# A change to a kernel

A Trainium2 kernel in raw Bass. Each change is traced through the code before it is run; then its result is given, and at the end why.

## The inputs

From the reference program:

~~~python
D_MODEL = 1024
BATCH = 1
SEQ = 256
DEPTH = 2
MIX_WIDTH = D_MODEL
HEAD_DIM = 64
ATTN_WIDTH = D_MODEL // 2
N_Q_HEADS = ATTN_WIDTH // HEAD_DIM
N_KV_HEADS = N_Q_HEADS // 4
KV_WIDTH = N_KV_HEADS * HEAD_DIM
WINDOW = 128
BLOCK = 128
ROPE_THETA = 500000.0
ROPE_DIM = HEAD_DIM // 4
CONV_WIDTH = D_MODEL // 4
CONV_K = 3
POOL_WIDTH = D_MODEL // 4
POOL_WINDOWS = (2, 4, 8, 16)
POOL_GROUP = POOL_WIDTH // len(POOL_WINDOWS)
IN_WIDTH = ATTN_WIDTH + 2 * KV_WIDTH + 3 * CONV_WIDTH + POOL_WIDTH
IN_SPLITS = (ATTN_WIDTH,
             ATTN_WIDTH + KV_WIDTH,
             ATTN_WIDTH + 2 * KV_WIDTH,
             ATTN_WIDTH + 2 * KV_WIDTH + CONV_WIDTH,
             ATTN_WIDTH + 2 * KV_WIDTH + 2 * CONV_WIDTH,
             ATTN_WIDTH + 2 * KV_WIDTH + 3 * CONV_WIDTH)
PEER_HEADS = 8
PEER_NKEYS = 128
PEER_EXPERTS = PEER_NKEYS * PEER_NKEYS
PEER_QDIM = 256
PEER_TOPK = 16
PEER_CHUNK = 128
EPS = 1e-6
MASK_VALUE = -1e30
RMS_EPS = 1e-6
Q_BLOCK = 128
def setup_inputs(seed=0):
    out = dict(first_inputs(seed))
    for name, value in second_inputs(seed + 1).items():
        if name != "x":
            out[name + "_2"] = value
    return out
def setup_inputs(seed=0):
    import zlib
    import numpy as np
    out = dict(_drawn_inputs(seed))
    spreads = {}
    factors = {'norm1_g': 3.192,
     'norm2_g': 20.043,
     'q_norm_g': 8.0,
     'k_norm_g': 8.0,
     'attn_sink': 8.0,
     'mla_q_norm_2': 5.907,
     'mla_kv_norm_2': 2.963,
     'pool_scale': 2.942,
     'rel_bias_2': 3.349,
     'norm_mix_post_2': 6.021,
     'norm_mlp_pre_2': 5.667,
     'norm_mlp_post_2': 6.268,
     'diff_lambda_2': 6.849,
     'diff_subln_2': 8.0}
    for name, (base, spread) in spreads.items():
        noise = np.random.default_rng([zlib.crc32(name.encode()), seed]).standard_normal(out[name].shape)
        drawn = base * np.exp(spread * noise) if base else spread * noise
        out[name] = __import__('jax').numpy.asarray(drawn.astype(out[name].dtype))
    for name, factor in factors.items():
        out[name] = (out[name] * factor).astype(out[name].dtype)
    return out
~~~

## The kernel

This version passes the check below. Parts that the changes do not touch are left out, as marked.

~~~python
from contextlib import ExitStack
import numpy as np
import concourse.bass as bass
from concourse import mybir
F32 = mybir.dt.float32
F32R = mybir.dt.float32r
I32 = mybir.dt.int32
U32 = mybir.dt.uint32
ALU = mybir.AluOpType
ACT = mybir.ActivationFunctionType
X = mybir.AxisListType.X
P = 128
D = 1024
S = 256
T = S // P
KD = D // P
DEPTH = 2
EPS = 1e-6
NEG = -1e30
HD = 64
QW, KVW, CW, PW = 512, 128, 256, 256
QKH = (QW + KVW) // HD
PH, PK = 8, 16
NKEYS = 128
PLACES = 2
HALVES = ((0, 0), (0, 1), (1, 0))
TOKG = 4
STEP = 8
POOLQ = 2
DH, MH, LH = 4, 4, 8
NOPE, ROPE2, VD = 64, 32, 64
LQ = NOPE + ROPE2
QR, KVR = 256, 128
FF = 4096
NB = 3
BW = 512
BUCKETS = 32
GC = D // 512
TWO_PI_HI = 6.28125
TWO_PI_MID = 0.0019340515136718750
TWO_PI_LO = 2 * np.pi - TWO_PI_HI - TWO_PI_MID
ARENA = 39424
N_CONSTS = 7
ROUND_MAGIC = 1.5 * 2 ** 23
class Ring:
    def __init__(self, full, free, uses, per_full=1):
        self.full, self.free, self.per_full = full, free, per_full
        self.at, self.per, self.base = {}, {}, {}
        n, base = len(full), 0
        for block, names in uses.items():
            assert len(names) % n == 0, (block, len(names), n)
            self.base[block], self.per[block] = base, len(names) // n
            base += DEPTH * self.per[block]
            for i, name in enumerate(names):
                self.at[block, name] = (i % n, i // n)
    def buf(self, block, name):
        return self.at[block, name][0]
    def count(self, block, l, name):
        return self.base[block] + l * self.per[block] + self.at[block, name][1] + 1
    def free_at(self, block, l, name):
        return self.free[self.buf(block, name)], self.count(block, l, name)
    def full_at(self, block, l, name, more=0):
        return self.full[self.buf(block, name)], (self.count(block, l, name) + more) * self.per_full
    def emptied_at(self, block, l, name):
        return self.free[self.buf(block, name)], self.count(block, l, name) + 1
    def full_sem(self, block, name):
        return self.full[self.buf(block, name)]
    def free_sem(self, block, name):
        return self.free[self.buf(block, name)]
class Signal:
    def __init__(self, sem, a=0, b=0, step=1, primed=0):
        self.sem, self.step, self.primed = sem, step, primed
        self.per = {"a": a, "b": b}
        self.base = {"a": 0, "b": DEPTH * a}
    def at(self, block, l, k):
        return self.sem, (self.base[block] + l * self.per[block] + k) * self.step + self.primed
    def two_before(self, block, l, k):
        return self.sem, self.base[block] + l * self.per[block] + k
class Region:
    def __init__(self, tensor, start=0):
        self.t, self.at = tensor, start
    def take(self, *shape):
        n = int(np.prod(shape))
        v = self.t[:, self.at:self.at + n]
        self.at += n
        if len(shape) == 2:
            v = v.rearrange("p (a b) -> p a b", a=shape[0])
        elif len(shape) == 3:
            v = v.rearrange("p (a b c) -> p a b c", a=shape[0], b=shape[1])
        elif len(shape) == 4:
            v = v.rearrange("p (a b c d) -> p a b c d", a=shape[0], b=shape[1], c=shape[2])
        return v
def spread(ap, axis, n):
    v = ap.unsqueeze(axis)
    shape = list(v.shape)
    shape[axis] = n
    return v.broadcast_to(shape)
SLABS = {
# ... lines 99 to 104 left out
ACCS = {
# ... lines 106 to 110 left out
         + [f"up{i}" for i in range(8)] + ["dn0", "dn1"],
}
TURNS = {
    "a": [f"h1_{i}" for i in range(4)] + ["keys", "q0", "q1", "k"] + [f"pv{g}" for g in range(4)]
         + ["mix0", "mix1"] + [f"h2_{i}" for i in range(4)] + ["pairs0", "pairs1"],
    "b": [f"h_{i}" for i in range(4)] + [f"pv{g}" for g in range(4)] + ["cq", "ckv", "pv4", "pv5"]
         + [f"qm{i}" for i in range(4)] + [f"km{i}" for i in range(4)] + [f"pv{g}" for g in range(6, 10)]
         + [f"bt{i}" for i in range(6)] + [f"mx_{i}" for i in range(4)] + [f"hm_{i}" for i in range(4)],
}
PROBS = {
    "a": [f"pt{g}_{i}" for g in range(4) for i in range(2)],
    "b": [f"pt{g}_{i}" for g in range(10) for i in range(2)],
}
SLAB_ENDS = {
    "a": {},
    "b": {"misc": "misc1", "uq": "uq1", "ukv": "ukv1", "br0": "br0_1", "br1": "br1_1", "br2": "br2_1", "dn7": "dn1"},
}
def two_blocks(nc, io, out):
    ctx = ExitStack()
    with ctx:
        def sem(name):
            return ctx.enter_context(nc.semaphore(name))
        def sb(name, shape, dt=F32):
            return ctx.enter_context(nc.sbuf_tensor(name, shape, dt))
        acc = ctx.enter_context(nc.psum_tensor("acc", [P, 2, 4, S], F32))
        prob_ps = ctx.enter_context(nc.psum_tensor("prob_ps", [P, 2, 512], F32))
        turn_ps = ctx.enter_context(nc.psum_tensor("turn_ps", [P, 2, 512], F32))
        y_ps = acc[:].rearrange("p b (n x) s -> p b n (x s)", n=2)
        slabs = Ring([sem("slab_full0"), sem("slab_full1")], [None, None], SLABS, per_full=32)
        accs = Ring([sem("acc_full0"), sem("acc_full1")], [sem("acc_free0"), sem("acc_free1")], ACCS)
        turns = Ring([sem("turn_full0"), sem("turn_full1")], [sem("turn_free0"), sem("turn_free1")], TURNS)
# ... lines 142 to 176 left out
        wt_ready = Signal(sem("wt_ready"), a=NKEYS)
        v_used = Signal(sem("v_used"), a=NKEYS)
        u_in = [Signal(sem(f"u_in{q}"), a=NKEYS // PLACES, step=16) for q in range(PLACES)]
        v_in = [Signal(sem(f"v_in{q}"), a=NKEYS // PLACES, step=16) for q in range(PLACES)]
        y_full = Signal(sem("y_full"), a=1)
        layer_done = Signal(sem("layer_done"), a=1, b=1)
        down_used = Signal(sem("down_used"), b=8)
        lam_dot = Signal(sem("lam_dot"), b=1)
        lam_exp = Signal(sem("lam_exp"), b=1)
        relu_done = Signal(sem("relu_done"), b=8)
        u_ready = Signal(sem("u_ready"), b=8)
        t5_in = sem("t5_in")
        t5_row = sem("t5_row")
        t5_kept = sem("t5_kept")
        t5_out = sem("t5_out")
        t5_skew = sem("t5_skew")
        t5_flip = sem("t5_flip")
        t5_done = sem("t5_done")
        stored = sem("stored")
        passed = {e: sem(f"passed_{e}") for e in ("sp", "pe", "dve", "pool")}
# ... lines 197 to 200 left out
        with ExitStack() as first:
            arena, slab, hT = (first.enter_context(nc.sbuf_tensor(n, shape, F32)) for n, shape in
                               (("arena", [P, ARENA]), ("slab", [P, 2, 4096]), ("hT", [P, KD, S])))
        with ExitStack() as second:
            def half(name, shape, dt=F32R):
                return second.enter_context(nc.sbuf_tensor(name, shape, dt))
# ... lines 207 to 243 left out
        G = Region(arena).take(NKEYS, S)
# ... lines 245 to 288 left out
        assert rc.at <= ARENA, rc.at
        rd = Region(arena)
        bn = rd.take(T, D)
        wpre, wpost, wmpre, wmpost = rd.take(D), rd.take(D), rd.take(D), rd.take(D)
        subln = rd.take(P)
        cqg, ckvg = rd.take(QR), rd.take(KVR)
        dlam = rd.take(4, HD)
        bias = rd.take(8, T, S)
        causal = rd.take(T, S)
        qk4 = Region(arena, rd.at)
        dqT, dkT, mqT, mkT = (rd.take(4, S) for _ in range(4))
        qmT, kmT = qk4.take(LH, S), qk4.take(LH, S)
        dv, mv = rd.take(T, 512), rd.take(T, 512)
        cc = rd.take(T, 416)
        g_at = rd.at
        gates = rd.take(T, NB * D)
        uT_at = g_at
        q_at = rd.at
        qn = rd.take(T, LH * LQ)
        kv = rd.take(T, LH * 128)
        kf = rd.take(T, LH * LQ)
        brT = Region(arena, q_at).take(12, S)
        uT = Region(arena, uT_at).take(FF // P, S)
        ob = rd.take(T, NB * BW)
        smb = rd.take(2, 4, S)
        pTb = rd.take(2, 4, 2, P)
        bt = rd.take(T, 512)
        bt2 = rd.take(T, 256)
        cqT, ckvT = rd.take(2, S), rd.take(S)
        assert rd.at <= ARENA, rd.at
        skewed = Region(arena, q_at).take(8, T, S)
        flip = Region(arena, g_at).take(P)
        onehot = Region(arena, g_at + 128).take(512)
        relb = Region(arena, g_at + 640).take(8)
        t5row = Region(arena, g_at + 704).take(512)
        t5_dram = nc.dram_tensor("t5_rows", [8, 512], F32).ap()
        def qpair(t, j):
            return z[:, t, j * P:j * P + P]
        def acc_nat(b, n=512):
            return acc[:, b].rearrange("p (t x) s -> p t (x s)", t=2)[:, :, 0:n]
        def t5_bank(h):
            return acc[:, h % 2, 0:2].rearrange("p x s -> p (x s)")
        def turn_blocks(b):
            return turn_ps[:, b].rearrange("p (k s) -> p k s", k=2)
# ... lines 333 to 354 left out
        def sm_of(block):
            return sm if block == "a" else smb
        def pT_of(block):
            return pT if block == "a" else pTb
        def slab_at(name, block):
            return slab[:, slabs.buf(block, name), :]
        def wait_slab_free(sp, block, l, i):
            names = SLABS[block]
            if i >= 2:
                lay, prev, blk = l, names[i - 2], block
            elif block == "a":
                return
            else:
                return
            if prev.startswith("dn") and prev not in SLAB_ENDS[blk]:
                sp.wait_ge(*down_used.at(blk, lay, int(prev[2:]) + 1))
            else:
                sp.wait_ge(*accs.full_at(blk, lay, SLAB_ENDS[blk].get(prev, prev)))
            sp.sem_inc(passed["sp"], 1)
        def load_halves(sp, block, name, halves):
            for dst, src in halves:
                sp.dma_start(dst, src).then_inc(slabs.full_sem(block, name), 16)
        def columns(block, name, w, n0, n):
            dst = slab_at(name, block).rearrange("p (k n) -> p k n", k=KD)[:, :, 0:n]
            src = w.rearrange("(k p) n -> p k n", p=P)[:, :, n0:n0 + n]
            return [(dst[:, 4 * i:4 * i + 4], src[:, 4 * i:4 * i + 4]) for i in range(2)]
        def rows512(block, name, w):
            dst = slab_at(name, block).rearrange("p (k n) -> p k n", k=4)
            src = w.rearrange("(k p) n -> p k n", p=P)
            return [(dst[:, 2 * i:2 * i + 2], src[:, 2 * i:2 * i + 2]) for i in range(2)]
        def slabs_a(sp, l):
# ... lines 386 to 397 left out
            v = io["peer_v"][l].rearrange("(n p) d -> n p d", p=P)
            sp.wait_ge(*accs.full_at("a", l, "wq2"))
            sp.sem_inc(passed["sp"], 1)
            for q in range(PLACES):
                sp.dma_start(expert_u[:, q], u[q]).then_inc(u_in[q].sem, 16)
                sp.dma_start(expert_v[:, q], v[q]).then_inc(v_in[q].sem, 16)
            def next_u(i, q):
                sp.wait_ge(*ut_full.at("a", l, i - 1))
                sp.sem_inc(passed["sp"], 1)
                sp.dma_start(expert_u[:, q], u[i]).then_inc(u_in[q].sem, 16)
            def next_v(i, q):
                sp.wait_ge(*v_lo.at("a", l, i - 1))
                sp.sem_inc(passed["sp"], 1)
                sp.dma_start(expert_v[:, q], v[i]).then_inc(v_in[q].sem, 16)
            next_u(2, 0)
            with sp.Fori(0, NKEYS // 2 - 2) as it:
                for q in range(2):
                    next_u(it * 2 + (3 + q), (3 + q) % 2)
                    next_v(it * 2 + (2 + q), q)
            next_u(NKEYS - 1, 1)
            next_v(NKEYS - 2, 0)
            next_v(NKEYS - 1, 1)
        def slabs_b(sp, l):
            w = io["w_in_2"][l]
            cols = {"dq": 0, "dk": 512, "dv": 1024, "mq": 1536, "mk": 2048, "mv": 2560, "misc": 3072}
            for i, name in enumerate(SLABS["b"]):
                wait_slab_free(sp, "b", l, i)
                if name in cols:
                    halves = columns("b", name, w, cols[name], 416 if name == "misc" else 512)
                elif name == "uq":
                    dst = slab_at(name, "b")[:, 0:2 * 768].rearrange("p (k n) -> p k n", k=2)
                    src = io["mla_w_uq_2"][l].rearrange("(k p) n -> p k n", p=P)
                    halves = [(dst[:, k], src[:, k]) for k in range(2)]
                elif name == "ukv":
                    dst = slab_at(name, "b")
                    src = io["mla_w_ukv_2"][l]
                    halves = [(dst[:, 512 * k:512 * k + 512], src[:, 512 * k:512 * k + 512]) for k in range(2)]
                elif name.startswith("g"):
                    halves = columns("b", name, w, 3488 + 512 * int(name[1:]), 512)
                elif name.startswith("br"):
                    halves = rows512("b", name, io["w_branch_2"][l][int(name[2:])])
                elif name.startswith("wo"):
                    halves = columns("b", name, io["w_out_2"][l], 512 * int(name[2:]), 512)
                elif name.startswith("up"):
                    halves = columns("b", name, io["w_up_2"][l], 512 * int(name[2:]), 512)
                else:
                    j = int(name[2:])
                    halves = rows512("b", name, io["w_down_2"][l][512 * j:512 * j + 512, :])
                load_halves(sp, "b", name, halves)
        block_ = ctx.enter_context(nc.Block())
        @block_.sync
        def _(sp):
            sp.dma_start(x[:], io["x"][0].rearrange("(t p) d -> p t d", p=P)).then_inc(x_in, 16)
            with sp.Fori(0, DEPTH) as l:
                slabs_a(sp, l)
                sp.wait_ge(*v_used.at("a", l, NKEYS))
                sp.sem_inc(passed["sp"], 1)
            with sp.Fori(0, DEPTH) as l:
                slabs_b(sp, l)
                sp.wait_ge(*accs.full_at("b", l, "dn0"))
                sp.wait_ge(*accs.full_at("b", l, "dn1"))
                sp.sem_inc(passed["sp"], 1)
            sp.wait_ge(*layer_done.at("b", DEPTH - 1, 1))
            sp.dma_start(out[0].rearrange("(t p) d -> p t d", p=P), x[:]).then_inc(stored, 16)
            sp.wait_ge(stored, 16)
        @block_.tensor
        def _(pe):
            def matmul_nat(dst, lhs, w, name, block, k_of, n, ks=KD, t_only=T, start=True, stop=True):
                for t in range(t_only):
                    for k in range(ks):
                        ins = pe.matmul(dst[:, t, 0:n], lhs[:, k, t * P:t * P + P], w(k),
                                        start=start and k == 0, stop=stop and k == ks - 1)
                return ins
            def w8(block, name):
                v = slab_at(name, block).rearrange("p (k n) -> p k n", k=KD)
                return lambda k, a=0, n=512: v[:, k, a:a + n]
            def gemm_nat(block, l, use, name=None, a=0, n=512, lhs=None):
                name = name or use
                w = w8(block, name)
                pe.wait_ge(*slabs.full_at(block, l, name))
                pe.wait_ge(*accs.free_at(block, l, use))
                dst = acc_nat(accs.buf(block, use))
                matmul_nat(dst, hT if lhs is None else lhs, lambda k: w(k, a, n), name, block, None, n)\
                    .then_inc(accs.full_sem(block, use), 1)
            def columns_T(dst, w, lhs, a):
                for k in range(KD):
                    ins = pe.matmul(dst, w(k, a, P), lhs[:, k, :], start=(k == 0), stop=(k == KD - 1))
                return ins
            def gemm_T(block, l, use):
                w = w8(block, use)
                pe.wait_ge(*slabs.full_at(block, l, use))
                pe.wait_ge(*accs.free_at(block, l, use))
                for j in range(4):
                    ins = columns_T(acc[:, accs.buf(block, use), j, :], w, hT, j * P)
                ins.then_inc(accs.full_sem(block, use), 1)
            def turn(block, l, use, blocks, rows=P):
                pe.wait_ge(*turns.free_at(block, l, use))
                b = turns.buf(block, use)
                for i, src in enumerate(blocks):
                    ins = pe.transpose(turn_ps[0:rows, b, i * P:i * P + P], src, ident[:])
                ins.then_inc(turns.full_sem(block, use), 1)
            def turn_rows(block, l, prefix, src, chunks=KD):
                for g in range(chunks // 2):
                    turn(block, l, f"{prefix}{g}",
                         [src[:, t, (2 * g + c) * P:(2 * g + c + 1) * P] for c in range(2) for t in range(T)])
            def wait_turned(block, l, *uses):
                for u in uses:
                    pe.wait_ge(*turns.emptied_at(block, l, u))
            def score(block, l, g):
                d = group(block, g)
                use = f"sc{g}"
                pe.wait_ge(*accs.free_at(block, l, use))
                b = accs.buf(block, use)
                for hh in range(2):
                    for t in range(T):
                        ins = pe.matmul(acc[:, b, 2 * hh + t, :], d["q"](hh, t), d["k"](hh), start=True, stop=True)
                ins.then_inc(accs.full_sem(block, use), 1)
            def turn_probs(block, l, g):
                p = sm_of(block)[:, g % 2]
                pe.wait_ge(*p_ready.at(block, l, g + 1))
                for i in range(2):
                    use = f"pt{g}_{i}"
                    pe.wait_ge(*probs.free_at(block, l, use))
                    for u in range(2):
                        for kt in range(2):
                            ins = pe.transpose(prob_ps[:, probs.buf(block, use), (2 * u + kt) * P:(2 * u + kt + 1) * P],
                                               p[:, 2 * i + u, kt * P:kt * P + P], ident[:])
                    ins.then_inc(probs.full_sem(block, use), 1)
# ... lines 526 to 624 left out
                def route(c):
                    pe.wait_ge(*accs.emptied_at("a", l, f"wq{c}"))
                    pe.wait_ge(*accs.free_at("a", l, f"s{c}"))
                    b = accs.buf("a", f"s{c}")
                    for t in range(T):
                        for j in range(4):
                            ins = pe.matmul(acc[:, b, 2 * t + j // 2, (j % 2) * P:(j % 2) * P + P],
                                            pqT[:, c % 2, j, t * P:t * P + P], keysT[:, j % 2, :],
                                            start=True, stop=True)
                    ins.then_inc(accs.full_sem("a", f"s{c}"), 1)
# ... lines 635 to 654 left out
                def turn_u(i, m):
                    u = expert_u[:, m % 2]
                    pe.wait_ge(*u_in[m % 2].at("a", l, i // 2 + 1 if isinstance(i, int) else loop_var[0] * 2 + (3 + m // 2)))
                    if not (isinstance(i, int) and i == 0):
                        pe.wait_ge(*ut_act.at("a", l, i))
                        pe.wait_ge(*ut_dve.at("a", l, i))
                    for k in range(KD):
                        ins = pe.transpose(turn_ps[:, k // 4, (k % 4) * P:(k % 4 + 1) * P], u[:, k * P:k * P + P], ident[:])
                    ins.then_inc(ut_full.sem, 1)
                loop_var = [None]
                def activations(i, m):
                    pe.wait_ge(*ut_act.at("a", l, i + 1))
                    pe.wait_ge(*ut_dve.at("a", l, i + 1))
                    if not (isinstance(i, int) and i < 2):
                        pe.wait_ge(*gelu_done.at("a", l, i - 1))
                    for k in range(KD):
                        for n, (uh, hh) in enumerate(HALVES):
                            ins = pe.matmul(prob_ps[:, m % 2, 0:S], utr[:, m % 2, uh, k * P:k * P + P], hTr[:, hh, k, :],
                                            start=(k == 0 and n == 0), stop=(k == KD - 1 and n == 2))
                    ins.then_inc(am_full.sem, 1)
# ... lines 675 to 720 left out
            with pe.Fori(0, DEPTH) as l:
# ... lines 722 to 775 left out
                for i in range(2):
# ... lines 777 to 779 left out
                    for t in range(T):
                        ins = pe.matmul(dst[:, t, :], ckvT[:, t * P:t * P + P], wkv[:, 512 * i:512 * i + 512],
                                        start=True, stop=True)
                    ins.then_inc(accs.full_sem("b", use), 1)
                gemm_nat("b", l, "g2")
                pe.wait_ge(*qk_ready.at("b", l, 3))
# ... lines 786 to 813 left out
                for c in range(NB):
                    wait_turned("b", l, f"bt{2 * c}", f"bt{2 * c + 1}")
                    pe.wait_ge(*slabs.full_at("b", l, f"br{c}"))
                    w = slab_at(f"br{c}", "b").rearrange("p (k n) -> p k n", k=4)
                    for n in range(GC):
                        use = f"br{c}_{n}"
                        pe.wait_ge(*accs.free_at("b", l, use))
                        dst = acc_nat(accs.buf("b", use))
                        for t in range(T):
                            for k in range(4):
                                ins = pe.matmul(dst[:, t, :], brT[:, 4 * c + k, t * P:t * P + P],
                                                w[:, k, 512 * n:512 * n + 512], start=(k == 0), stop=(k == 3))
                        ins.then_inc(accs.full_sem("b", use), 1)
                pe.wait_ge(*mix_ready.at("b", l, 4))
                turn_rows("b", l, "mx_", bn)
                wait_turned("b", l, "mx_2", "mx_3")
                gemm_nat("b", l, "wo0")
                gemm_nat("b", l, "wo1")
                pe.wait_ge(*h_ready.at("b", l, 2))
                turn_rows("b", l, "hm_", bn)
                wait_turned("b", l, "hm_2", "hm_3")
                for i in range(8):
                    gemm_T("b", l, f"up{i}")
                pe.wait_ge(*accs.free_at("b", l, "dn0"))
                pe.wait_ge(*accs.free_at("b", l, "dn1"))
                for j in range(8):
                    pe.wait_ge(*slabs.full_at("b", l, f"dn{j}"))
                    pe.wait_ge(*u_ready.at("b", l, j + 1))
                    w = slab_at(f"dn{j}", "b").rearrange("p (k n) -> p k n", k=4)
                    for n in range(GC):
                        dst = acc_nat(accs.buf("b", f"dn{n}"))
                        for t in range(T):
                            for k in range(4):
                                ins = pe.matmul(dst[:, t, :], uT[:, 4 * j + k, t * P:t * P + P],
                                                w[:, k, 512 * n:512 * n + 512],
                                                start=(j == 0 and k == 0), stop=(j == 7 and k == 3))
                        if j == 7:
                            ins.then_inc(accs.full_sem("b", f"dn{n}"), 1)
                    if j < 7:
                        ins.then_inc(down_used.sem, 1)
                pe.drain().then_inc(down_used.sem, 1)
        def keep_turned(eng, block, l, use, dst, rows=P, n=512):
            eng.wait_ge(*turns.full_at(block, l, use))
            src = turn_ps[0:rows, turns.buf(block, use), 0:n]
            if len(dst.shape) == 3:
                src = src.rearrange("p (k s) -> p k s", k=dst.shape[1])
            copy(eng, dst, src).then_inc(turns.free_sem(block, use), 1)
        def copy(eng, dst, src):
            return eng.copy(dst, src) if eng is nc.scalar else eng.tensor_copy(dst, src)
        def keep_probs(eng, block, l, g, i):
            use = f"pt{g}_{i}"
            eng.wait_ge(*probs.full_at(block, l, use))
            dst = pT_of(block)[:, g % 2, 2 * i:2 * i + 2].rearrange("p u k s -> p (u k s)")
            copy(eng, dst, prob_ps[:, probs.buf(block, use), :]).then_inc(probs.free_sem(block, use), 1)
        @block_.scalar
        def _(act):
            act = nc.scalar
            def load(sem, dst, src):
                act.dma_start(dst, src).then_inc(sem, 16)
            def wide(row, n):
                return row.unsqueeze(0).broadcast_to([P, n])
            def keep_acc(block, l, use, *pairs):
                act.wait_ge(*accs.full_at(block, l, use))
                for dst, src in pairs[:-1]:
                    act.copy(dst, src)
                act.copy(*pairs[-1]).then_inc(accs.free_sem(block, use), 1)
            def nat(block, use, n=512):
                return acc_nat(accs.buf(block, use), n)
            def whole(block, use):
                return acc[:, accs.buf(block, use)]
            def exps(block, l, g):
                act.wait_ge(*sm_ready.at(block, l, g + 1))
                s = sm_of(block)
                if block == "a":
                    act.activation(esink[:, g % 2], esink[:, g % 2], ACT.Exp)
                for u in range(4):
                    ins = act.activation(s[:, g % 2, u], s[:, g % 2, u], ACT.Exp, bias=nm[:, g % 2, u:u + 1],
                                         accum_out=den[:, g % 2, u:u + 1])
                ins.then_inc(p_ready.sem, 1)
# ... lines 893 to 952 left out
                def wq_kept(c):
                    keep_acc("a", l, f"wq{c}", (pqT[:, c % 2], whole("a", f"wq{c}")))
                def s_kept(c):
                    src = whole("a", f"s{c}").rearrange("p (t x) s -> p t (x s)", t=2)
                    keep_acc("a", l, f"s{c}", (scores[:, :, 4 * c:4 * c + 4].rearrange("p t b k -> p t (b k)"), src))
# ... lines 958 to 972 left out
                def u_high(i, m):
                    act.wait_ge(*ut_full.at("a", l, i + 1))
                    act.copy(utr[:, m % 2, 0], turn_ps[:].rearrange("p b s -> p (b s)")).then_inc(ut_act.sem, 1)
                def gelu(i, m):
                    act.wait_ge(*am_full.at("a", l, i + 1))
                    if not (isinstance(i, int) and i < 2):
                        act.wait_ge(*wt_ready.at("a", l, i - 1))
                    act.activation(ga[:, m % 2, :], prob_ps[:, m % 2, 0:S], ACT.Gelu).then_inc(gelu_done.sem, 1)
                def v_high(i, m, place):
                    act.wait_ge(*v_in[m % 2].at("a", l, place + 1))
                    if not (isinstance(i, int) and i == 0):
                        act.wait_ge(*v_used.at("a", l, i))
                    act.copy(vr[:, 0], expert_v[:, m % 2]).then_inc(v_hi.sem, 1)
# ... lines 986 to 1012 left out
            with act.Fori(0, DEPTH) as l:
# ... lines 1014 to 1026 left out
                def gate_kept(i):
                    use = f"g{i}"
                    act.wait_ge(*accs.full_at("b", l, use))
                    act.activation(gates[:, :, 512 * i:512 * i + 512], nat("b", use), ACT.Tanh, scale=0.5)\
                        .then_inc(accs.free_sem("b", use), 1)
                keep_acc("b", l, "dq", (dqT, whole("b", "dq")))
                keep_acc("b", l, "dk", (dkT, whole("b", "dk")))
# ... lines 1034 to 1038 left out
                keep_probs(act, "b", l, 1, 0)
                act.wait_ge(*turns.full_at("b", l, "pv0"))
                exps("b", l, 2)
                keep_acc("b", l, "mk", (mkT, whole("b", "mk")))
# ... lines 1043 to 1072 left out
                keep_probs(act, "b", l, 8, 0)
                exps("b", l, 9)
                keep_probs(act, "b", l, 9, 0)
                for c in range(NB):
                    keep_turned(act, "b", l, f"bt{2 * c}", brT[:, 4 * c:4 * c + 2])
                for g in (0, 2):
                    keep_turned(act, "b", l, f"mx_{g}", hT[:, 2 * g:2 * g + 2, :])
                for n in range(GC):
                    keep_acc("b", l, f"wo{n}", (bn[:, :, 512 * n:512 * n + 512], nat("b", f"wo{n}")))
                for g in (0, 2):
                    keep_turned(act, "b", l, f"hm_{g}", hT[:, 2 * g:2 * g + 2, :])
                for i in range(8):
                    use = f"up{i}"
                    act.wait_ge(*accs.full_at("b", l, use))
                    if i >= 2:
                        act.wait_ge(*u_ready.at("b", l, i - 1))
                    act.activation(smb[:, i % 2], whole("b", use), ACT.Relu).then_inc(accs.free_sem("b", use), 1)
                for n in range(GC):
                    keep_acc("b", l, f"dn{n}", (bn[:, :, 512 * n:512 * n + 512], nat("b", f"dn{n}")))
                act.wait_ge(*layer_done.at("b", l, 1))
        @block_.gpsimd
        def _(pool):
            def inverse_roots(block, l, k, n):
                nc.gpsimd.wait_ge(*var_ready.at(block, l, k))
                nc.gpsimd.tensor_tensor(rstd[:, 0:n], var[:, 0:n], neghalf[:, 0:n], ALU.pow).then_inc(rstd_ready.sem, 1)
            nc.gpsimd.wait_ge(consts_in, 16 * N_CONSTS)
            with nc.gpsimd.Fori(0, DEPTH) as l:
                for k, n in enumerate((T, T * QKH, T)):
                    inverse_roots("a", l, k + 1, n)
                nc.gpsimd.wait_ge(*turns.emptied_at("a", l, "pairs0"))
                nc.gpsimd.sem_inc(passed["pool"], 1)
                with nc.gpsimd.Fori(0, S // TOKG // STEP) as it:
                    nc.gpsimd.tensor_copy(second_keys, pairsT[:, 1, bass.ds(it * (STEP * TOKG), STEP * TOKG)])
                    nc.gpsimd.drain()
                    for j in range(STEP):
                        n = it * STEP + j
                        nc.gpsimd.wait_ge(*gates_full.two_before("a", l, n + 1))
                        nc.gpsimd.sem_inc(passed["pool"], 1)
                        for q in range(POOLQ):
                            tok = j * TOKG + q
                            ins = nc.gpsimd.tensor_scalar(rows[:, j % 2, 1, q, :], iota[:], second_keys[:, tok:tok + 1],
                                                          None, ALU.is_equal)
                        ins.then_inc(plain_rows.sem, 1)
                    nc.gpsimd.drain()
            with nc.gpsimd.Fori(0, DEPTH) as l:
                for k, n in enumerate((T, 2 * T, T * DH, T, T, T)):
                    inverse_roots("b", l, k + 1, n)
        @block_.vector
        def _(dve_):
            dve = nc.vector
            def mean_squares(rows, scratch, n, at=0):
                for t in range(T):
                    ins = dve.tensor_tensor_reduce(scratch[:, t], rows[:, t], rows[:, t], 1.0 / n, EPS, ALU.mult,
                                                   ALU.add, var[:, at + t:at + t + 1])
                return ins
            def square_means(sq, rows, heads, n, at=0):
                dve.tensor_tensor(sq, rows, rows, ALU.mult)
                dve.drain()
                dve.tensor_reduce(var[:, at:at + heads].rearrange("p (t h) -> p t h", t=T),
                                  sq.rearrange("p t (h e) -> p t h e", e=n), X, ALU.add)
                dve.drain()
                return dve.tensor_scalar(var[:, at:at + heads], var[:, at:at + heads], 1.0 / n, EPS, ALU.mult, ALU.add)
            def scaled(block, l, k, dst, rows, gain):
                dve.wait_ge(*rstd_ready.at(block, l, k))
                for t in range(T):
                    ins = dve.scalar_tensor_tensor(dst[:, t], rows[:, t], rstd[:, t:t + 1], gain, ALU.mult, ALU.mult)
                return ins
            def modulated(block, l, k, gain, shift):
                mean_squares(x, hn, D).then_inc(var_ready.sem, 1)
                scaled(block, l, k, hn, x, gain)
                dve.drain()
                dve.tensor_tensor(hn[:, :, :], hn[:, :, :], spread(shift, 1, T), ALU.add).then_inc(h_ready.sem, 1)
            def rotate(heads1, heads2, cos, sin, tmp):
                n = heads1.shape[2]
                c, s = spread(cos, 2, n), spread(sin, 2, n)
                dve.tensor_tensor(tmp[0], heads1, c, ALU.mult)
                dve.tensor_tensor(tmp[1], heads2, s, ALU.mult)
                dve.tensor_tensor(tmp[2], heads2, c, ALU.mult)
                dve.tensor_tensor(tmp[3], heads1, s, ALU.mult)
                dve.drain()
                dve.tensor_tensor(heads1, tmp[0], tmp[1], ALU.subtract)
                return dve.tensor_tensor(heads2, tmp[2], tmp[3], ALU.add)
# ... lines 1155 to 1176 left out
            def sums(block, l, g):
                dve.wait_ge(*p_ready.at(block, l, g + 1))
                if block == "a":
                    dve.tensor_tensor(den[:, g % 2], den[:, g % 2], esink[:, g % 2], ALU.add)
                    dve.drain()
                dve.reciprocal(rden[:, g % 2], den[:, g % 2])
                keep_probs(dve, block, l, g, 1)
# ... lines 1184 to 1391 left out
                def u_low(i, m):
                    dve.wait_ge(*ut_act.at("a", l, i + 1))
                    dve.tensor_tensor(utr[:, m % 2, 1], turn_ps[:].rearrange("p b s -> p (b s)"),
                                      utr[:, m % 2, 0].bitcast(F32), ALU.subtract).then_inc(ut_dve.sem, 1)
                def weighted(i, m):
                    dve.wait_ge(*gelu_done.at("a", l, i + 1))
                    row = G[:, i, :] if isinstance(i, int) else G[:, bass.ds(i, 1), :].rearrange("p a s -> p (a s)")
                    g = ga[:, m % 2, :]
                    dve.tensor_tensor(g, g, row, ALU.mult)
                    dve.drain()
                    dve.tensor_copy(wtr[:, m % 2, 0], g)
                    dve.drain()
                    dve.tensor_tensor(wtr[:, m % 2, 1], g, wtr[:, m % 2, 0].bitcast(F32), ALU.subtract)\
                        .then_inc(wt_ready.sem, 1)
                def v_low(i, m):
                    dve.wait_ge(*v_hi.at("a", l, i + 1))
                    dve.tensor_tensor(vr[:, 1], expert_v[:, m % 2], vr[:, 0].bitcast(F32), ALU.subtract)\
                        .then_inc(v_lo.sem, 1)
# ... lines 1410 to 1436 left out
            with dve.Fori(0, DEPTH) as l:
# ... lines 1438 to 1519 left out
                for c in range(NB):
                    for n in range(GC):
                        use, cols = f"br{c}_{n}", slice(512 * n, 512 * n + 512)
                        dve.wait_ge(*accs.full_at("b", l, use))
                        if c == 0 and n == 0:
                            dve.wait_ge(*accs.emptied_at("b", l, "g5"))
                        gcol = gates[:, :, c * D + 512 * n:c * D + 512 * n + 512]
                        for t in range(T):
                            ins = dve.scalar_tensor_tensor(bt[:, t], gcol[:, t], 1.0, acc_nat(accs.buf("b", use))[:, t],
                                                           ALU.add, ALU.mult)
                        ins.then_inc(accs.free_sem("b", use), 1)
                        dve.drain()
                        for t in range(T):
# ... lines 1533 to 1539 left out
                def add_normed(k, gain):
                    btf = bt.rearrange("p t e -> p (t e)")
                    for t in range(T):
                        dve.tensor_tensor_reduce(btf, bn[:, t], bn[:, t], 1.0 / D, EPS, ALU.mult, ALU.add, var[:, t:t + 1])
                        dve.drain()
                    dve.drain().then_inc(var_ready.sem, 1)
                    dve.wait_ge(*rstd_ready.at("b", l, k))
                    for t in range(T):
                        dve.scalar_tensor_tensor(bn[:, t], bn[:, t], rstd[:, t:t + 1], gain, ALU.mult, ALU.mult)
                    dve.drain()
                    return dve.tensor_tensor(x[:], x[:], bn[:, :, :], ALU.add)
                for g in (1, 3):
                    keep_turned(dve, "b", l, f"mx_{g}", hT[:, 2 * g:2 * g + 2, :])
                dve.wait_ge(*accs.emptied_at("b", l, "wo0"))
                dve.wait_ge(*accs.emptied_at("b", l, "wo1"))
                add_normed(4, wpost)
                dve.drain()
                mean_squares(x, bn, D).then_inc(var_ready.sem, 1)
                scaled("b", l, 5, bn, x, wmpre).then_inc(h_ready.sem, 1)
                for g in (1, 3):
                    keep_turned(dve, "b", l, f"hm_{g}", hT[:, 2 * g:2 * g + 2, :])
                for i in range(8):
                    dve.wait_ge(*accs.emptied_at("b", l, f"up{i}"))
                    dve.tensor_tensor(uT[:, 4 * i:4 * i + 4], smb[:, i % 2], smb[:, i % 2], ALU.mult).then_inc(u_ready.sem, 1)
                dve.wait_ge(*accs.emptied_at("b", l, "dn0"))
                dve.wait_ge(*accs.emptied_at("b", l, "dn1"))
                add_normed(6, wmpost).then_inc(layer_done.sem, 1)
                dve.drain()
def constants():
    tok = np.arange(S)
    rel = tok[:, None] - tok[None, :]
    def tiles(m):
        return np.ascontiguousarray(m.reshape(T, P, S).transpose(1, 0, 2)).astype(np.float32)
# ... lines 1573 to 1598 left out
def kernel(**inputs):
# ... lines 1600 to 1602 left out
    arrays, io = {}, {}
    for name, a in {**inputs, **constants()}.items():
        a = np.ascontiguousarray(a)
        arrays[f"in_{name}"] = a
        io[name] = nc.dram_tensor(f"in_{name}", a.shape, mybir.dt.from_np(a.dtype), kind="ExternalInput").ap()
    out = nc.dram_tensor("out_x", (1, S, D), F32, kind="ExternalOutput").ap()
# ... lines 1609 to 1612 left out
~~~

## The check

Each version is built for the chip and then run in the instruction-level simulator with its race detector on. The run must end, and the outputs must be finite and agree with the reference within bounds. A version can fail by a data race, a semaphore race, a deadlock, NaN or inf, wrong values, a read of memory that it has not written, or a refusal by the build. The simulator fills memory that was never written with NaN and refuses most reads of bytes that still belong to an earlier tile. The race detector takes semaphore waits and drains, with what follows from them, as order. Queue order serves between TensorE's matmuls and transposes, except in the row-tile case below; on another engine it does not order a compute instruction's write after an earlier compute instruction's read, whatever the distance. It also counts as data races, when nothing orders them, two engines on one PSUM bank and 32-partition quadrant, reads included; two matmuls from different row tiles of one tiling mode into one bank and quadrant; and two Pool instructions in which different Q7 cores both read or both write the same 16 partitions, the cores being counted from each operand's start partition. A wait on an engine's compute instruction covers its earlier compute instructions. Most reads of SBUF or PSUM bytes last written under another tensor's name are refused, padding included.

## Change 1, to the kernel above

~~~diff
--- before.py
+++ after.py
@@ -117,6 +117,7 @@
          + [f"qm{i}" for i in range(4)] + [f"km{i}" for i in range(4)] + [f"pv{g}" for g in range(6, 10)]
          + [f"bt{i}" for i in range(6)] + [f"mx_{i}" for i in range(4)] + [f"hm_{i}" for i in range(4)],
 }
+MLP = SLABS["b"][-16:]
 PROBS = {
     "a": [f"pt{g}_{i}" for g in range(4) for i in range(2)],
     "b": [f"pt{g}_{i}" for g in range(10) for i in range(2)],
@@ -183,7 +184,10 @@
         down_used = Signal(sem("down_used"), b=8)
         lam_dot = Signal(sem("lam_dot"), b=1)
         lam_exp = Signal(sem("lam_exp"), b=1)
-        relu_done = Signal(sem("relu_done"), b=8)
+        hm_hi = Signal(sem("hm_hi"), b=4)
+        mlp_hi = Signal(sem("mlp_hi"), b=32)
+        mlp_lo = Signal(sem("mlp_lo"), b=32)
+        mlp_half = Signal(sem("mlp_half"), b=15)
         u_ready = Signal(sem("u_ready"), b=8)
         t5_in = sem("t5_in")
         t5_row = sem("t5_row")
@@ -295,7 +299,8 @@
         dlam = rd.take(4, HD)
         bias = rd.take(8, T, S)
         causal = rd.take(T, S)
-        qk4 = Region(arena, rd.at)
+        qk_at = rd.at
+        qk4 = Region(arena, qk_at)
         dqT, dkT, mqT, mkT = (rd.take(4, S) for _ in range(4))
         qmT, kmT = qk4.take(LH, S), qk4.take(LH, S)
         dv, mv = rd.take(T, 512), rd.take(T, 512)
@@ -308,14 +313,30 @@
         kv = rd.take(T, LH * 128)
         kf = rd.take(T, LH * LQ)
         brT = Region(arena, q_at).take(12, S)
-        uT = Region(arena, uT_at).take(FF // P, S)
         ob = rd.take(T, NB * BW)
         smb = rd.take(2, 4, S)
         pTb = rd.take(2, 4, 2, P)
+        relu_b = Region(arena, rd.at - 2048).take(2, 4, S)
+        hi_at = rd.at
         bt = rd.take(T, 512)
         bt2 = rd.take(T, 256)
         cqT, ckvT = rd.take(2, S), rd.take(S)
         assert rd.at <= ARENA, rd.at
+        with ExitStack() as third:
+            def place(name, *shape, dt=F32R):
+                return third.enter_context(nc.sbuf_tensor(name, [P, *shape], dt))
+            place("beside_weights", qk_at, dt=F32)
+            w_hi01 = place("w_hi01", 2, 2048)
+            hm_hi_r = place("hm_hi_r", KD, S)
+            place("beside_tokens", uT_at - qk_at - 6144, dt=F32)
+            uTr = place("uTr", 2, FF // P, S)
+            place("beside_relu", hi_at - uT_at - 2 * (FF // P) * S, dt=F32)
+            w_hi2 = place("w_hi2", 2048)
+            place("beside_high", ARENA - hi_at - 2048, dt=F32)
+            slab_lo = place("slab_lo", 2, 4096)
+            hm_lo_r = place("hm_lo_r", KD, S)
+        w_hi = [w_hi01[:, 0], w_hi01[:, 1], w_hi2[:]]
+        hm_r = [hm_hi_r, hm_lo_r]
         skewed = Region(arena, q_at).take(8, T, S)
         flip = Region(arena, g_at).take(P)
         onehot = Region(arena, g_at + 128).take(512)
@@ -417,11 +438,30 @@
             next_u(NKEYS - 1, 1)
             next_v(NKEYS - 2, 0)
             next_v(NKEYS - 1, 1)
+        def mlp_raw(name, where=slab):
+            ks = KD if name.startswith("up") else 4
+            v = where[:, slabs.buf("b", name), :]
+            return lambda h: v[:, 2048 * h:2048 * h + 2048].rearrange("p (k n) -> p k n", k=ks)
+        def mlp_source(name, l):
+            if name.startswith("up"):
+                src, a, n = io["w_up_2"][l], 512 * int(name[2:]), 256
+            else:
+                src, a, n = io["w_down_2"][l][512 * int(name[2:]):512 * int(name[2:]) + 512, :], 0, 512
+            src = src.rearrange("(k p) n -> p k n", p=P)
+            return lambda h: src[:, :, a + n * h:a + n * h + n]
+        def mlp_high(u):
+            return w_hi[u % 3].rearrange("p (k n) -> p k n", k=KD if u < 16 else 4)
+        def mlp_operand(u, part):
+            return mlp_high(u) if part == 0 else mlp_raw(MLP[u // 2], slab_lo)(u % 2)
         def slabs_b(sp, l):
             w = io["w_in_2"][l]
             cols = {"dq": 0, "dk": 512, "dv": 1024, "mq": 1536, "mk": 2048, "mv": 2560, "misc": 3072}
             for i, name in enumerate(SLABS["b"]):
-                wait_slab_free(sp, "b", l, i)
+                if name in MLP[2:]:
+                    sp.wait_ge(*mlp_half.at("b", l, MLP.index(name) - 1))
+                    sp.sem_inc(passed["sp"], 1)
+                else:
+                    wait_slab_free(sp, "b", l, i)
                 if name in cols:
                     halves = columns("b", name, w, cols[name], 416 if name == "misc" else 512)
                 elif name == "uq":
@@ -438,12 +478,15 @@
                     halves = rows512("b", name, io["w_branch_2"][l][int(name[2:])])
                 elif name.startswith("wo"):
                     halves = columns("b", name, io["w_out_2"][l], 512 * int(name[2:]), 512)
-                elif name.startswith("up"):
-                    halves = columns("b", name, io["w_up_2"][l], 512 * int(name[2:]), 512)
+                if name[:2] in ("up", "dn"):
+                    s = MLP.index(name)
+                    dst, src = mlp_raw(name), mlp_source(name, l)
+                    sp.dma_start(dst(0), src(0)).then_inc(slabs.full_sem("b", name), 16)
+                    if s >= 2:
+                        wait_slab_free(sp, "b", l, i)
+                    sp.dma_start(dst(1), src(1)).then_inc(slabs.full_sem("b", name), 16)
                 else:
-                    j = int(name[2:])
-                    halves = rows512("b", name, io["w_down_2"][l][512 * j:512 * j + 512, :])
-                load_halves(sp, "b", name, halves)
+                    load_halves(sp, "b", name, halves)
         block_ = ctx.enter_context(nc.Block())
         @block_.sync
         def _(sp):
@@ -833,24 +876,38 @@
                 turn_rows("b", l, "hm_", bn)
                 wait_turned("b", l, "hm_2", "hm_3")
                 for i in range(8):
-                    gemm_T("b", l, f"up{i}")
+                    use = f"up{i}"
+                    pe.wait_ge(*accs.free_at("b", l, use))
+                    for h in range(2):
+                        u = 2 * i + h
+                        pe.wait_ge(*mlp_lo.at("b", l, u + 1))
+                        for j in range(2):
+                            for k in range(KD):
+                                for n, (wp, hp) in enumerate(HALVES):
+                                    ins = pe.matmul(acc[:, accs.buf("b", use), 2 * h + j, :],
+                                                    mlp_operand(u, wp)[:, k, j * P:j * P + P], hm_r[hp][:, k, :],
+                                                    start=(k == 0 and n == 0), stop=(k == KD - 1 and n == 2))
+                        ins.then_inc(*((accs.full_sem("b", use), 1) if h else (mlp_half.sem, 1)))
                 pe.wait_ge(*accs.free_at("b", l, "dn0"))
                 pe.wait_ge(*accs.free_at("b", l, "dn1"))
                 for j in range(8):
-                    pe.wait_ge(*slabs.full_at("b", l, f"dn{j}"))
                     pe.wait_ge(*u_ready.at("b", l, j + 1))
-                    w = slab_at(f"dn{j}", "b").rearrange("p (k n) -> p k n", k=4)
                     for n in range(GC):
+                        u = 16 + 2 * j + n
+                        pe.wait_ge(*mlp_lo.at("b", l, u + 1))
                         dst = acc_nat(accs.buf("b", f"dn{n}"))
                         for t in range(T):
                             for k in range(4):
-                                ins = pe.matmul(dst[:, t, :], uT[:, 4 * j + k, t * P:t * P + P],
-                                                w[:, k, 512 * n:512 * n + 512],
-                                                start=(j == 0 and k == 0), stop=(j == 7 and k == 3))
+                                for m, (wp, up) in enumerate(HALVES):
+                                    ins = pe.matmul(dst[:, t, :], uTr[:, up, 4 * j + k, t * P:t * P + P],
+                                                    mlp_operand(u, wp)[:, k, :], start=(j == 0 and k == 0 and m == 0),
+                                                    stop=(j == 7 and k == 3 and m == 2))
                         if j == 7:
                             ins.then_inc(accs.full_sem("b", f"dn{n}"), 1)
-                    if j < 7:
-                        ins.then_inc(down_used.sem, 1)
+                        elif n == 0:
+                            ins.then_inc(mlp_half.sem, 1)
+                        else:
+                            ins.then_inc(down_used.sem, 1)
                 pe.drain().then_inc(down_used.sem, 1)
         def keep_turned(eng, block, l, use, dst, rows=P, n=512):
             eng.wait_ge(*turns.full_at(block, l, use))
@@ -1079,14 +1136,32 @@
                     keep_turned(act, "b", l, f"mx_{g}", hT[:, 2 * g:2 * g + 2, :])
                 for n in range(GC):
                     keep_acc("b", l, f"wo{n}", (bn[:, :, 512 * n:512 * n + 512], nat("b", f"wo{n}")))
-                for g in (0, 2):
-                    keep_turned(act, "b", l, f"hm_{g}", hT[:, 2 * g:2 * g + 2, :])
-                for i in range(8):
-                    use = f"up{i}"
-                    act.wait_ge(*accs.full_at("b", l, use))
-                    if i >= 2:
-                        act.wait_ge(*u_ready.at("b", l, i - 1))
-                    act.activation(smb[:, i % 2], whole("b", use), ACT.Relu).then_inc(accs.free_sem("b", use), 1)
+                def slab_high(i):
+                    act.wait_ge(*slabs.full_at("b", l, MLP[i]))
+                    for u in (2 * i, 2 * i + 1):
+                        if u >= 3:
+                            before = MLP[(u - 3) // 2]
+                            if (u - 3) % 2 == 0:
+                                act.wait_ge(*mlp_half.at("b", l, (u - 3) // 2 + 1))
+                            elif before.startswith("up"):
+                                act.wait_ge(*accs.full_at("b", l, before))
+                            else:
+                                act.wait_ge(*down_used.at("b", l, int(before[2:]) + 1))
+                        act.copy(mlp_high(u), mlp_raw(MLP[i])(u % 2)).then_inc(mlp_hi.sem, 1)
+                slab_high(0)
+                for g in range(4):
+                    act.wait_ge(*turns.full_at("b", l, f"hm_{g}"))
+                    act.copy(hm_r[0][:, 2 * g:2 * g + 2].rearrange("p k s -> p (k s)"),
+                             turn_ps[:, turns.buf("b", f"hm_{g}"), :]).then_inc(hm_hi.sem, 1)
+                for i in range(16):
+                    if i < 15:
+                        slab_high(i + 1)
+                    if i < 8:
+                        use = f"up{i}"
+                        act.wait_ge(*accs.full_at("b", l, use))
+                        if i >= 2:
+                            act.wait_ge(*u_ready.at("b", l, i - 1))
+                        act.activation(relu_b[:, i % 2], whole("b", use), ACT.Relu).then_inc(accs.free_sem("b", use), 1)
                 for n in range(GC):
                     keep_acc("b", l, f"dn{n}", (bn[:, :, 512 * n:512 * n + 512], nat("b", f"dn{n}")))
                 act.wait_ge(*layer_done.at("b", l, 1))
@@ -1556,11 +1631,29 @@
                 dve.drain()
                 mean_squares(x, bn, D).then_inc(var_ready.sem, 1)
                 scaled("b", l, 5, bn, x, wmpre).then_inc(h_ready.sem, 1)
-                for g in (1, 3):
-                    keep_turned(dve, "b", l, f"hm_{g}", hT[:, 2 * g:2 * g + 2, :])
-                for i in range(8):
-                    dve.wait_ge(*accs.emptied_at("b", l, f"up{i}"))
-                    dve.tensor_tensor(uT[:, 4 * i:4 * i + 4], smb[:, i % 2], smb[:, i % 2], ALU.mult).then_inc(u_ready.sem, 1)
+                def slab_low(i):
+                    for u in (2 * i, 2 * i + 1):
+                        dve.wait_ge(*mlp_hi.at("b", l, u + 1))
+                        dve.tensor_tensor(mlp_operand(u, 1), mlp_raw(MLP[i])(u % 2), mlp_high(u).bitcast(F32),
+                                          ALU.subtract).then_inc(mlp_lo.sem, 1)
+                slab_low(0)
+                for g in range(4):
+                    dve.wait_ge(*hm_hi.at("b", l, g + 1))
+                    hi, lo = (r[:, 2 * g:2 * g + 2].rearrange("p k s -> p (k s)") for r in hm_r)
+                    dve.tensor_tensor(lo, turn_ps[:, turns.buf("b", f"hm_{g}"), :], hi.bitcast(F32), ALU.subtract)\
+                        .then_inc(turns.free_sem("b", f"hm_{g}"), 1)
+                for i in range(16):
+                    if i < 15:
+                        slab_low(i + 1)
+                    if i < 8:
+                        r = relu_b[:, i % 2]
+                        uh, ul = (uTr[:, part, 4 * i:4 * i + 4] for part in range(2))
+                        dve.wait_ge(*accs.emptied_at("b", l, f"up{i}"))
+                        dve.tensor_tensor(r, r, r, ALU.mult)
+                        dve.drain()
+                        dve.tensor_copy(uh, r)
+                        dve.drain()
+                        dve.tensor_tensor(ul, r, uh.bitcast(F32), ALU.subtract).then_inc(u_ready.sem, 1)
                 dve.wait_ge(*accs.emptied_at("b", l, "dn0"))
                 dve.wait_ge(*accs.emptied_at("b", l, "dn1"))
                 add_normed(6, wmpost).then_inc(layer_done.sem, 1)
~~~

### Trace

1. The hunks in order.
- `MLP = SLABS["b"][-16:]`: sixteen slab names, by the rings up0..up7, dn0..dn7.
- Semaphores: `relu_done` goes; `hm_hi` (4), `mlp_hi` (32), `mlp_lo` (32), `mlp_half` (15) come.
- `qk_at` is named.
- `uT` goes; `relu_b` and `hi_at` come; the scope `third` places F32R tensors `w_hi01`, `hm_hi_r`, `uTr`, `w_hi2`, `slab_lo`, `hm_lo_r` among fillers.
- Helpers `mlp_raw`, `mlp_source`, `mlp_high`, `mlp_operand`.
- SP: MLP slabs load as two halves with separate waits.
- PE: up and down matmuls in three parts on `acc`.
- ACT: `slab_high`, `hm_hi` copies out of `turn_ps`, Relu into `relu_b`.
- DVE: `slab_low`, low parts of hm, squares split into `uTr`.

2. Do the new tensors land where meant? In floats, `rd` gives 2048+4096+128+384+256+4096+512, so `qk_at` = 11520. `g_at` = 11520+4096+2048+832 = 18496, `q_at` = 24640, `ob` starts at 29760, `smb` at 32832, `pTb` at 34880, `hi_at` = 36928.
Fillers: `beside_tokens` 832, `beside_relu` 2048, `beside_high` 448, all positive. The sum before `slab_lo` is 39424 = ARENA, so `slab_lo` has the offset of `slab` and `hm_lo_r` that of `hT`, provided `third` starts where `first` did. Lines 197 to 200 and 207 to 243 are left out.
`uTr` spans 18496..34880, `relu_b` covers `pTb`, `w_hi2` covers `bt` and `bt2`. Total space equals that of `first`.

3. Is anything read under the wrong name? `slab_low` reads `slab` bytes written by DMA as `slab`, and writes the same bytes as `slab_lo`, which PE reads as `slab_lo`. The next DMA rewrites them as `slab`. `relu_b` is written and read as `arena`.
`w_hi2` overlays `bt`, which `add_normed` uses only as the output `btf`. Its first write is u=2, in `slab_high(1)`, behind the ACT waits on `hm_g` turns, which follow `h_ready` 2 and so `add_normed(4)`. `add_normed(6)` follows `emptied_at("dn1")`, after PE's last read (u=29).
`w_hi01` overlays dq/dk/mq/mk and qm/km; its write follows `keep_acc("wo1")`, a wait on PE that covers the score reads. Reads in the next layer lie in left-out lines (attended, group, values, masked).

4. Do the slab sources match? Up: columns `512*i + 256*h`, destination [P,8,256] = 2048. PE takes `j*P` for j in 0,1 into `acc[:, b, 2h+j]`, the order `uTr[4i+..]` expects. Down: rows 512j.., columns `512*h`, [P,4,512]; u = 16+2j+n gives half n and `MLP[8+j]`. `mlp_high` uses k=8 for u<16 and k=4 above. Shapes agree.

5. Do the counts add up per layer? `mlp_half`: eight from up h=0, seven from dn j<7 n=0, 15. `down_used`: seven from n=1 plus the drain, 8. `mlp_hi` and `mlp_lo`: `slab_*(0)` plus i+1 for i<15, 16 slabs times 2 = 32. `hm_hi`: 4. Each turn `hm_g` gets one free increment, now from DVE. All match.

6. SP waits. For s=2 (up2): `mlp_half.at(1)` is PE finishing u=0, the bytes half 0 overwrites; then `wait_slab_free` waits `accs.full_at("up0")` for half 1. For s=10 (dn2): `mlp_half` 9 is dn0 n=0, then `down_used` 1. For s=15: `mlp_half` 14 is dn5 n=0, then `down_used` 6. For s=0,1 the old wait on wo0/wo1 stands before both halves. PE's read of u follows `mlp_lo` u+1, which follows the ACT and DVE reads of the raw half, so those are covered too.

7. Can `slab_full` be met by mixed increments? Half 0 of slab s is issued after `mlp_half` s-1, which follows ACT's wait for the full 32 of slab s-2 on the same semaphore. ACT waits for all 32. No overlap of two slabs on one count remains.

8. The three high buffers. Writing u needs PE done with u-3. u=3: `mlp_half` 1 (u=0). u=4: full of up0 (u=1). u=19: `mlp_half` 9 (u=16). u=20: `down_used` 1 (u=17). u=31: `mlp_half` 15 (u=28, dn6 n=0). DVE's read of high u-3 precedes PE's use. Across layers ACT waits `layer_done`. Correct.

9. Is there a cycle? ACT at i: `slab_high(i+1)` needs PE through u=2i, and the slab needs PE through u=2i-1. PE at up_i needs `free_at(up_i)`, the Relu of up(i-2), issued earlier. DVE at i: `slab_low(i+1)`, then the square of i. At i=7, ACT `slab_high(8)` needs up6 full and `mlp_half` 8, then Relu 7. At i=8, `slab_high(9)` u=19 needs dn0 n=0, which needs both Relus (done), `u_ready` 1 and `mlp_lo` 17 (done at i=7). The start: `slab_high(0)` needs wo0 full only. Every wait points backwards.

10. `turn_ps` banks. ACT reads bank g%2 after `turn_full`, DVE after `hm_hi` g+1, PE rewrites after DVE's free. One PSUM input on the DVE subtract. PE's `wait_turned("hm_2","hm_3")` orders both hm parts before the up matmuls. `hm_lo_r` overwrites `hT` after `emptied_at("wo1")`.

11. Accumulation in up. `acc[:, b]` is 1024 floats, two banks; slots 2h and 2h+1 share bank 2b+h. Group j=0 finishes its 24 matmuls before j=1 starts, and a start clears bits, not data (the Trainium skill, PSUM — Partial Sum Buffer). In down, each (n,t) owns a whole 512-column bank with one start at j=0,k=0,m=0. Relu reads buffer b only after h=1.

12. `relu_b` and `uTr`. ACT writes `relu_b[i%2]` after `u_ready` i-1, DVE's last read of that slot; for i<2 the earlier `pTb` readers are behind PE waits. DVE has drains between square, copy and subtract. `uTr` is first written after `emptied_at("up0")`, when gates, `brT`, `ob` and `smb` are spent. PE waits `u_ready` j+1 for chunks 4j..4j+3. The next layer's writes follow `layer_done`.

13. Same-engine neighbours. The two subtracts in `slab_low` touch separate halves and separate high buffers. `slab_low(i+1)` after the `ul` subtract shares no bytes. `slab_low(0)` after `scaled` shares none with `bn`.

14. The in-place subtract: output `slab_lo`, input `slab`, same start and same pattern, `tensor_tensor` with no two-port mode, so each element is read before it is written. Whether the checker refuses an output named differently from its own input, the Trainium skill does not say; the read precedes the write within the instruction.

15. Operands: F32R outputs from `act.copy`, `dve.tensor_copy` and `tensor_tensor` go to SBUF; both matmul operands are F32R; DMAs go F32 to F32 `slab`, no cast on SP. HALVES (0,0),(0,1),(1,0) drops only low times low, a small term. Three semaphores net are added.

16. No fault is certain and none was traced on the printed lines. The riskiest new access is the rewrite of a slab half while the other half is still in use, closed by `sp.wait_ge(*mlp_half.at("b", l, MLP.index(name) - 1))` and the second `wait_slab_free`. Next is the overlay placement, resting on left-out lines. The version should pass.

Verdict before the run: it passes the check (chance of passing: 77 in 100).

### Result

The version passed the check.

## Why change 1 passed

A near version failed with a data race:

~~~text
RaceCondition: Single-core race (core 0)
WRITE(slab) without proper synchronization with prior op READ(slab_lo) which is PE instruction #14170, but this WRITE is only synchronized with PE instructions through #14167. The current op is SDMA packets on HWDGE queue of SP (qSPDynamicHW) engines 0,1,2,3,4,5,6,7,8,9,10,11,12,13,14,15 (#657 on engine 0).
Prior Instruction I-4134 :  PE Matmult out=[dt.float32@acc_set+512:[[2048, 128], [1, 256]]] in=[dt.float32r@hm_hi_r_set:[[2048, 128], [1, 256]], dt.float32r@slab_lo_set+256:[[8192, 128], [1, 128]]] start_tensor_calc=False stop_tensor_calc=False tile_size=(128, 128) tile_position=(0, 0) 
[cut]
~~~

From that version to this one:

~~~diff
--- before.py
+++ after.py
@@ -441,7 +441,6 @@
         def mlp_raw(name, where=slab):
             ks = KD if name.startswith("up") else 4
-            v = where[:, slabs.buf("b", name), :].rearrange("p (k n) -> p k n", k=ks)
-            n = v.shape[2] // 2
-            return lambda h: v[:, :, n * h:n * h + n]
+            v = where[:, slabs.buf("b", name), :]
+            return lambda h: v[:, 2048 * h:2048 * h + 2048].rearrange("p (k n) -> p k n", k=ks)
         def mlp_source(name, l):
             if name.startswith("up"):
~~~

The weak place is the reload of a slab half while PE still reads the other half of the same buffer. For slab s, SP issues half 0 after `sp.wait_ge(*mlp_half.at("b", l, MLP.index(name) - 1))` only. That wait says PE has finished half 0 of slab s-2. The wait for half 1, `wait_slab_free`, comes after the first DMA is issued. The code is therefore right only if half 0 holds the same bytes in both slabs. `v[:, 2048 * h:2048 * h + 2048]` ensures this: each half is one run of 2048 floats, whatever `ks` is.

The near version cut the halves inside each k row. In an up slab (k=8, rows of 512), half 1 covers floats 256..511 of each row. In a down slab (k=4, rows of 1024), half 0 covers floats 0..511 of each row, and so takes in up half 1's bytes in the rows k=0, 2, 4 and 6. The message fits: the prior read is `slab_lo_set+256`, a matmul with `hm_hi_r`, so an up matmul on half 1, k=0. The offset lies in slab buffer 0, and half 0 of one up slab does not reach float 256 of another, so the writer is half 0 of dn0 over up6, the first change of layout. It is ordered only through #14167, before #14170.

The rule is the message's, for a DMA's write over bytes that another engine reads: the write needs a wait that covers the earlier read. On a chip (not run), an early DMA could replace low weights still to be read.

The trace in hindsight. Step 2 is short by one tensor: `w_hi2` spans 36928..38976 and covers `cqT` as well as `bt` and `bt2`. Step 6 decided it: `mlp_half.at(1)` is PE finishing "the bytes half 0 overwrites", and `wait_slab_free` guards half 1. Step 16 named this access as the riskiest. Step 4 gave 2048 floats per half for both layouts. The trace did not run s=8 and s=9, where the layout changes from k=8 to k=4, and did not name the contiguous slice as the closing line.

Steps 2, 3 and 12 rested on left-out lines: where `third` starts, and the next layer's reads of overlaid bytes. The pass settles for the simulator that the overlay raised no refusal and that the subtract from `slab` into `slab_lo` (step 14) is accepted. It settles nothing about the chip.

To carry over. When a buffer is reloaded in parts under separate waits, check that each part covers the same bytes in the old and the new use. Run by hand the trips where the view's shape changes, here k=8 to k=4.
